# A change to a kernel

A Trainium2 kernel in raw Bass. Each change is traced through the code before it is run; then its result is given, and at the end why.

## The inputs

From the reference program:

~~~python
D_MODEL = 1024
BATCH = 1
SEQ = 512
DEPTH = 2
DEC_BATCH = 8
DEC_SEQ = 8
PAST_LEN = 4096
PAGE_SIZE = 128
N_MIXERS = 2
N_LAYERS_A = (DEPTH + 1) // 2
N_LAYERS_B = DEPTH // 2
PLE_DIM = 256
CONV_W = 4
D_RNN = 1536
N_BLOCKS_A = 6
BLOCK_A = D_RNN // N_BLOCKS_A
LRU_C = 8.0
INNER_M = 2 * D_MODEL
N_HEADS_M = 4
HEAD_DIM_M = INNER_M // N_HEADS_M
QKV_BLOCK = 4
N_QKV_BLOCKS = INNER_M // QKV_BLOCK
CHUNK_M = 64
D_FF = ((8 * D_MODEL + 3 * 256 - 1) // (3 * 256)) * 256
EPS = 1e-6
kernel_name = "hybrid_rglru_mlstm_decoder_step"
~~~

The reference program's inputs, by name, type and shape:

~~~text
x_prompt: float32 [1, 512, 1024]
x_sample: float32 [8, 8, 1024]
state_rglru_conv: float32 [1, 8, 3, 1536]
state_rglru_h: float32 [1, 8, 1536]
state_mlstm_conv: float32 [1, 8, 3, 2048]
state_mlstm_C: float32 [1, 8, 4, 512, 512]
state_mlstm_n: float32 [1, 8, 4, 512]
state_mlstm_m: float32 [1, 8, 4]
p_prompt: float32 [2, 1, 512, 256]
p_sample: float32 [2, 8, 8, 256]
norm_mix: float32 [2, 1024]
norm_ffn: float32 [2, 1024]
norm_final: float32 [1024]
rg_w_in: float32 [1, 1024, 3072]
rg_conv_w: float32 [1, 4, 1536]
rg_conv_b: float32 [1, 1536]
rg_w_r: float32 [1, 6, 256, 256]
rg_b_r: float32 [1, 1536]
rg_w_i: float32 [1, 6, 256, 256]
rg_b_i: float32 [1, 1536]
rg_lambda: float32 [1, 1536]
rg_w_out: float32 [1, 1536, 1024]
ml_w_in: float32 [1, 1024, 4096]
ml_conv_w: float32 [1, 4, 2048]
ml_conv_b: float32 [1, 2048]
ml_w_q: float32 [1, 512, 4, 4]
ml_w_k: float32 [1, 512, 4, 4]
ml_w_v: float32 [1, 512, 4, 4]
ml_w_gates: float32 [1, 6144, 8]
ml_b_gates: float32 [1, 8]
ml_norm: float32 [1, 2048]
ml_w_out: float32 [1, 2048, 1024]
ffn_w_up: float32 [2, 1024, 5632]
ffn_w_down: float32 [2, 2816, 1024]
ple_w_proj: float32 [2, 256, 1024]
ple_w_gate: float32 [2, 1024, 1024]
ple_b_gate: float32 [2, 1024]
~~~

## The kernel

This version passes the check below. Parts that the changes do not touch are left out, as marked.

~~~python
import itertools
from contextlib import ExitStack, contextmanager
import concourse.bass as bass
from concourse import mybir
F32 = mybir.dt.float32
F32R = mybir.dt.float32r
ALU = mybir.AluOpType
ACT = mybir.ActivationFunctionType
ds = bass.ds
P = 128
D_MODEL, SEQ, DEC_B, DEC_S = 1024, 512, 8, 8
N_STOK = DEC_B * DEC_S
GROUP_T = N_STOK // 2
T = SEQ + N_STOK
# ... lines 15 to 19 left out
CX, CR, CI, CF = D_MODEL // P, D_RNN // P, INNER // P, D_FF // P
# ... lines 21 to 81 left out
TOKEN_TILES = [(i * P, min(P, T - i * P)) for i in range(-(-T // P))]
# ... lines 83 to 110 left out
def hybrid_trunk(nc, I, O):
    ctx = ExitStack()
    with ctx:
# ... lines 114 to 118 left out
        def sem(name, credit=0):
            s = ctx.enter_context(nc.semaphore(name))
            credits[id(s)] = credit
            return s
# ... lines 123 to 129 left out
        X = sb("X", [P, CX, T])
# ... lines 131 to 133 left out
        IDENT = sb("IDENT", [P, P])
# ... lines 135 to 139 left out
        RSTD_COLS = sb("RSTD_COLS", [P, 8])
# ... lines 141 to 178 left out
        with ExitStack() as p1:
            above(p1, "weights1", 24)
            A_HI, A_LO = sb_in(p1, "A_HI", kb36, F32R), sb_in(p1, "A_LO", kb36, F32R)
            G_HI, G_LO = sb_in(p1, "G_HI", kb36, F32R), sb_in(p1, "G_LO", kb36, F32R)
            B_HI, B_LO = sb_in(p1, "B_HI", kb36, F32R), sb_in(p1, "B_LO", kb36, F32R)
            GATE = sb_in(p1, "GATE", [P, 2, T])
            GATED = sb_in(p1, "GATED", [P, 2, T])
            P_ROWS = sb_in(p1, "P_ROWS", [P, len(TOKEN_TILES), PLE])
            GAIN_ROW = sb_in(p1, "GAIN_ROW", [P, D_MODEL])
# ... lines 188 to 214 left out
        with ExitStack() as pj:
            above(pj, "weightsj", 24 + 36)
            P_PROJ = sb_in(pj, "P_PROJ", [P, CX, T])
        P_HI, P_LO = G_HI[:, CX - 2:CX, :], G_LO[:, CX - 2:CX, :]
        with ExitStack() as pf:
            above(pf, "weightsf", 24 + 70)
            Y_ROWS = sb_in(pf, "Y_ROWS", [P, len(TOKEN_TILES), D_MODEL])
        with ExitStack() as p2:
# ... lines 223 to 234 left out
            V_ROWS = sb_in(p2, "V_ROWS", [P, len(TOKEN_TILES), HD])
# ... lines 236 to 253 left out
        EXP_NEG_M, DEN, SCALE_F = SQUARE_SUM[:, 0, :], SQUARE_SUM[:, 1, :], SQUARES[:, 1, :]
# ... lines 255 to 262 left out
        ps = ctx.enter_context(nc.psum_tensor("ps", [P, 8, 512], F32))
# ... lines 264 to 271 left out
        x_loaded = [sem(f"x_loaded{i}") for i in range(len(TOKEN_TILES))]
# ... lines 273 to 287 left out
        gelu_done, s_ready, a_ready = sem("gelu_done"), sem("s_ready"), sem("a_ready")
        v_in, v_ready, scan_done = sem("v_in"), sem("v_ready"), sem("scan_done", FIRST)
        y_ready, y_hi, y_lo = sem("y_ready"), sem("y_hi"), sem("y_lo", FIRST)
        silu_done = sem("silu_done")
        p_loaded, pt_hi, pt_ready = sem("p_loaded"), sem("pt_hi"), sem("pt_ready")
# ... lines 293 to 298 stand in the diff
        rows_ready = sem("rows_ready")
        lo_rows, gate_sel = sem("lo_rows"), sem("gate_sel")
        piece_done = sem("piece_done")
        bank_freed = [sem(f"bank{i}_freed") for i in range(8)]
        wbd_ready, sel_ready, v_stack_in, k_stack_in = sem("wbd_ready"), sem("sel_ready"), sem("v_stack_in"), sem("k_stack_in")
# ... lines 304 to 313 left out
        states_out, xf_ready = sem("states_out"), sem("xf_ready")
# ... lines 315 to 320 left out
        def psum4(s):
            return ps[:, 4 * s:4 * s + 4, 0:HALF_T]
        def gelu_of(s):
            return GELU_T[:, :, :] if s < RG_N - 1 else XB_PAD[:, :, TAIL:TAIL + T]
# ... lines 325 to 330 stand in the diff
                    t[:, :, pre + SEQ:pre + SEQ + DEC_B * seg].rearrange("p m (b t) -> p m b t", b=DEC_B)[:, :, :, lead:lead + DEC_S])
        def tight(t):
            return t[:, :, 0:SEQ], t[:, :, SEQ:T].rearrange("p m (b t) -> p m b t", b=DEC_B)
        block = ctx.enter_context(nc.Block())
# ... lines 335 to 337 left out
        def _(sp):
# ... lines 339 to 342 left out
            def slab(src):
# ... lines 344 to 347 left out
                sp.dma_start(W_RAW[:, s], src).then_inc(raw_loaded[s], 16)
            for i, (t0, n) in enumerate(TOKEN_TILES):
                src = I["x_prompt"][0, t0:t0 + n, :] if t0 < SEQ else I["x_sample"].rearrange("b t d -> (b t) d")
                sp.dma_start(X_ROWS[0:n, i, :], src).then_inc(x_loaded[i], 16)
            rg_in, rg_wr, rg_wi, rg_out = I["rg_w_in"][0], I["rg_w_r"][0], I["rg_w_i"][0], I["rg_w_out"][0]
            def rg_slab(src, own, dve_own):
# ... lines 354 to 359 left out
                sp.dma_start(W_RAW[:, s], src).then_inc(raw_loaded[s], 16)
# ... lines 361 to 367 left out
            def rg_block_slab(n, src):
                own, dve_own = freed_by(n - 4) if n >= 4 else (n - 3, None)
                rg_slab(src, own, dve_own)
# ... lines 371 to 383 left out
            for s in range(RG_N + 1):
# ... lines 385 to 387 left out
                if s == 0:
                    for dst, src in late_rows:
                        sp.dma_start(dst, src).then_inc(rows_loaded, 16)
# ... lines 391 to 406 left out
            def ffn(layer):
                up, down = I["ffn_w_up"][layer], I["ffn_w_down"][layer]
                for g0, gn in GROUPS:
                    with loop(sp, gn // 2, {lo_t: 8}) as j:
                        for off in (0, D_FF):
                            for k in range(4):
                                slab(w_slab(up, k, ds(j * 256 + off + g0 * P, 256)))
                    ks = gn // 2
                    with loop(sp, 1 if ks % 2 else 2, {lo_t: ks * (4 if ks % 2 else 2)}) as j:
                        for m in range(4 if ks % 2 else 2):
                            for k in range(ks):
                                slab(w_slab(down, g0 // 2 + k, ds(j * 512 + m * 256, 256)))
# ... lines 419 to 468 left out
            def spread_rows(h):
# ... lines 470 to 475 left out
                for k, c0 in enumerate((SEQ, T + SEQ, 2 * T)):
# ... lines 477 to 513 left out
            sp.dma_start(GAIN_ROW[:, :], I["norm_final"].rearrange("(o d) -> o d", o=1).broadcast_to([P, D_MODEL])).then_inc(gain_loaded, 16)
            ffn(1)
            ple(1)
            sp.wait_ge(states_out, 4)
            for dst, src in ((O["rg_conv_s"].rearrange("l b t d -> (l b t) d"), RG_ROWS[0:24, :]),
# ... lines 519 to 522 left out
                             (O["ml_conv_p"].rearrange("l b t d -> (l b t) d"), ML_ROWS[24:27, :]),
                             (O["ml_n_s"].rearrange("l b h (k p) -> (l b h k) p", p=P), N_ROWS[:, 0, :]),
                             (O["ml_n_p"].rearrange("l b h (k p) -> (l b h k) p", p=P), N_ROWS[0:16, 1, :])):
                sp.dma_start(dst, src).then_inc(stored, 16)
            with nc.allow_non_contiguous_dma(reason="m, 36 numbers"):
# ... lines 528 to 534 stand in the diff
            sp.wait_ge(y_stored, 16 * len(TOKEN_TILES))
            for slot in range(CSLOTS):
                sp.wait_ge(c_stored[slot], 16 * len(range(slot, HALVES, CSLOTS)) + 16 * FIRST)
            for half in range(2):
                sp.wait_ge(cp_stored[half], 16 * HEADS)
        @block.gpsimd
        def _(pool):
# ... lines 542 to 557 left out
            pool.memset(IDENT[:, :], 0.0).then_inc(pool_step, 1)
            pool.wait_ge(pool_step, step.adv())
            pool.affine_select(out=IDENT[:, :], in_=IDENT[:, :], compare_op=ALU.not_equal, fill=1.0, base=0,
# ... lines 561 to 637 left out
            def g_lo(j, dst_h, dst_l, src):
                pool.tensor_tensor(dst_l[:, ds(j * 2, 2), :], src[:, :, :], dst_h[:, ds(j * 2, 2), :].bitcast(F32),
                                   ALU.subtract).then_inc(y_lo, 1)
            def ffn(gh=G_HI, gl=G_LO):
                for g, (g0, gn) in enumerate(GROUPS):
                    with loop(pool, gn // 2, {slabs: 8, ys: 1}) as j:
                        for k in range(8):
                            split_lo()
                        pool.wait_ge(y_hi, ys.adv())
                        g_lo(j, gh, gl, GATED)
                    ks = gn // 2
                    n = 4 if ks % 2 else 2
                    with loop(pool, 4 // n, {slabs: ks * n}) as j:
                        for k in range(ks * n):
                            split_lo()
# ... lines 653 to 655 left out
                misc.adv()
                next_norm()
                with loop(pool, 2, {slabs: 8}) as j:
                    body(j)
# ... lines 660 to 668 stand in the diff
                        split_lo()
            ffn()
            ple()
            def link(ins):
                ins.then_inc(pool_step, 1)
                pool.wait_ge(pool_step, step.adv())
# ... lines 675 to 677 left out
            def row_selectors():
                pool.memset(SEL_B[:, :], 1.0)
                link(pool.memset(LO_BITS[:, :, :], 1.0))
                for t, first, n in ((SEL_B[:, :], 0, 2 * DEC_S), (LO_BITS[:, 0, :], DEC_S, DEC_S), (LO_BITS[:, 1, :], 2 * DEC_S, DEC_S)):
                    keep(t, [[-32, 4]], -first, 1)
                    keep(t, [[32, 4]], first + n - 1, -1)
                link(pool.tensor_tensor(LO_BITS[:, :, 0:2], LO_BITS[:, :, 0:2], LO_BITS[:, :, 2:4], ALU.add))
                link(pool.tensor_tensor(LO_BITS[:, :, 0:1], LO_BITS[:, :, 0:1], LO_BITS[:, :, 1:2], ALU.add))
                pool.tensor_scalar(LO_ROWS[:, :].unsqueeze(2), LO_BITS[:, :, 0:1], -1.0, None, ALU.mult).then_inc(lo_rows, 1)
            def gate_selector():
                link(pool.memset(GATE_SEL[:, :], 0.0))
                strips = IDENT[:, :].rearrange("p (j x) -> p j x", j=4)
                sel = GATE_SEL[:, :].rearrange("p (a b) -> p a b", b=4)[:, 0:9:8, :]
                for j in range(4):
                    link(pool.tensor_tensor(sel, sel, strips[:, j, 0:8].rearrange("p (a b) -> p a b", b=4), ALU.add))
# ... lines 693 to 710 left out
            link(pool.tensor_tensor(GATE_W[:, :, 0:2, :], GATE_W[:, :, 0:2, :], GATE_W[:, :, 2:4, :], ALU.add))
            for k in range(4):
                split_lo()
            link(pool.tensor_tensor(GATE_W[:, :, 0, :], GATE_W[:, :, 0, :], GATE_W[:, :, 1, :], ALU.add))
            w = GATE_W[:, :, 0, :]
            pool.tensor_tensor(GATE_FOLD[:, 0:CI, 0:8], w[:, 0:CI], w[:, CI:2 * CI], ALU.add)
# ... lines 717 to 733 left out
            def v_stack(h):
                for g in range(2):
                    t0 = SEQ + g * GROUP_T
# ... lines 737 to 741 left out
            def key_tokens(h):
# ... lines 743 to 745 left out
                for g in range(2):
                    t0 = SEQ + g * GROUP_T
# ... lines 748 to 791 left out
        def _(act):
# ... lines 793 to 797 left out
            def link(ins):
                ins.then_inc(act_step, 1)
                act.wait_ge(act_step, step.adv())
            def split_hi():
# ... lines 802 to 810 left out
                act.activation(W_HI[:, s], W_RAW[:, s], ACT.Copy).then_inc(hi_ready, 1)
            def split_per(n):
                return {slabs: n, **{t: n // 4 for t in raw_t}}
            def prep(c0, gain, hi, norm=True):
                act.wait_ge(x_ready, xr.adv())
                stand_alone(act)
                for m in range(2):
                    if gain is None:
                        ins = act.activation(hi[:, ds(c0 + m, 1), :], X[:, ds(c0 + m, 1), :], ACT.Copy)
                    else:
                        ins = act.activation(hi[:, ds(c0 + m, 1), :], X[:, ds(c0 + m, 1), :], ACT.Copy,
                                             scale=VECS1[:, ds(gain + c0 + m, 1)])
                ins.then_inc(xn_hi, 1)
                if norm:
# ... lines 825 to 828 left out
                    act.activation(SQUARES[:, :, :], X[:, ds(c0, 2), :], ACT.Square).then_inc(sq_ready, 1)
            def std(s):
                uses[s].adv()
                act.wait_ge(misc_done, misc.adv() + FIRST)
                act.activation(RSTD[:, :].rearrange("p (h n) -> p h n", h=2), ps[:, 4 * s:4 * s + 2, 0:HALF_T], ACT.Sqrt,
                               bias=EPS_COL[:, :], scale=1.0 / D_MODEL).then_inc(psum_freed[s], 1)
# ... lines 835 to 847 left out
            for dst, src in vec_rows:
                act.dma_start(dst, src).then_inc(vec1_loaded, 16)
            def row_sums(i):
                t0, n = TOKEN_TILES[i]
                act.wait_ge(x_loaded[i], 16)
                act.activation(SQUARES[0:n, :, :].rearrange("p m t -> p (m t)")[:, 0:D_MODEL], X_ROWS[0:n, i, :], ACT.Square,
                               accum_out=RSTD_COLS[0:n, i:i + 1]).then_inc(sums_in, 1)
# ... lines 855 to 865 left out
            act.activation(LAM8[:, 1, :], LAM8[:, 0, :], ACT.Exp, scale=-1.0).then_inc(lam_e, 1)
# ... lines 867 to 872 left out
            def xc_split(s):
# ... lines 874 to 878 left out
                act.activation(XC_HI[:, :, SEQ:T].rearrange("p m (b t) -> p m b t", b=DEC_B),
                               x[:, :, XB0:XB0 + DEC_B * SEG].rearrange("p m (b t) -> p m b t", b=DEC_B)[:, :, :, 0:DEC_S],
                               ACT.Copy).then_inc(xc_hi, 1)
# ... lines 882 to 915 left out
            def y_split(b):
                act.wait_ge(y_ready, b + 1)
                act.activation(Y_HI[:, 2 * b:2 * b + 2, :], Y_F32[:, :, :], ACT.Copy).then_inc(y_hi, 1)
# ... lines 919 to 970 left out
            def ffn(last_out, gh):
                for g, (g0, gn) in enumerate(GROUPS):
                    with loop(act, gn // 2, {**split_per(8), jobs: 8, uses[0]: 1, uses[1]: 1, blk: 1}) as j:
                        for k in range(4):
                            split_hi()
                        b = blk.adv()
                        act.wait_ge(psum_freed[0], uses[0].adv())
                        stand_alone(act)
                        act.activation(GATE[:, :, :], GATE[:, :, :], ACT.Silu).then_inc(silu_done, 1)
                        for k in range(4):
                            split_hi()
                        jobs.adv(8)
                        uses[1].adv()
                        act.wait_ge(y_ready, b)
                        stand_alone(act)
                        act.activation(gh[:, ds(2 * j, 2), :], GATED[:, :, :], ACT.Copy).then_inc(y_hi, 1)
                    ks = gn // 2
                    n = 4 if ks % 2 else 2
                    lastg = g == len(GROUPS) - 1
                    if lastg:
                        act.wait_ge(misc_done, misc.adv() + FIRST)
                        act.activation(P_HI[:, :, 0:SEQ], ps[:, 0:4:2, 0:SEQ], ACT.Copy)
                        act.activation(P_HI[:, :, SEQ:T], ps[:, 1:4:2, 0:N_STOK], ACT.Copy).then_inc(pt_hi, 1)
                        uses[0].adv()
                    with loop(act, 4 // n, {**split_per(ks * n), jobs: ks * n, uses[0]: n // 2, uses[1]: n // 2,
                                            xr: n if lastg else 0}) as j:
                        for m in range(n):
                            for k in range(ks):
                                split_hi()
                            jobs.adv(ks)
                            uses[(m + lastg) % 2].adv()
                            if lastg:
                                prep(4 * j + 2 * m, None, last_out, norm=False)
            def project(P_PROJ):
                for m in range(4):
# ... lines 1006 to 1009 left out
                    act.activation(pair4(P_PROJ[:, 2 * m:2 * m + 2, :]), psum4(s), ACT.Copy).then_inc(psum_freed[s], 1)
            def gate(s, c, bias):
                return act.activation(GATE[:, c].rearrange("p (h n) -> p h n", h=2), psv[:, s, c, :, 0:HALF_T], ACT.Sigmoid,
                                      bias=VECS2[:, ds(bias, 1)])
            def ple(P_PROJ, gain, dst, acc0):
                project(P_PROJ)
# ... lines 1016 to 1031 left out
            def tile_sum(piece, i, src):
                n, k = TOKEN_TILES[i][1], sums_t.adv()
                if k > 2:
                    act.wait_ge(tile_sums, k - 2)
                act.activation(SQUARES[0:n, k % 2, 0:src.shape[-1]], src, ACT.Square, accum_out=ROW_SUMS[0:n, piece, i:i + 1]).then_inc(tile_sums, 1)
            def last_ple(P_PROJ):
                project(P_PROJ)
                act.wait_ge(x_ready, xr.now())
                for m in range(4):
# ... lines 1041 to 1043 left out
                    if m == 3:
                        for i in range(4):
                            act.wait_ge(gained, i + 1)
                            tile_sum(0, i, ps[:, 4 + i, :])
                        act.wait_ge(gained, 5)
                        tile_sum(0, 4, ps[0:N_STOK, 4, :])
                        for i, (t0, n) in enumerate(TOKEN_TILES):
                            act.wait_ge(gained, 6 + i // 2)
                            tile_sum(1, i, ps[0:n, 5 + i // 2, i % 2 * 2 * P:i % 2 * 2 * P + 2 * P])
                    act.wait_ge(slab_used, jobs.adv(4) + 2 * RING)
                    uses[s].adv()
                    if m:
                        act.wait_ge(xf_ready, m)
                    for c in range(2):
                        ins = gate(s, c, C_PB + 8 + 2 * m + c)
                        if m == 3:
                            ins.then_inc(last_gate, 1)
                    if m < 3:
                        ins.then_inc(psum_freed[s], 1)
# ... lines 1063 to 1075 stand in the diff
                if n:
                    act.wait_ge(conv_done, RG_N + n + FIRST)
                act.activation(XM_PAD[:, :, XB0:XB0 + DEC_B * SEG].rearrange("p m (b t) -> p m b t", b=DEC_B)[:, :, :, 0:TAIL],
                               ML_CONV_IN[:, 2 * n:2 * n + 2, :].rearrange("p m (b t) -> p m b t", b=DEC_B), ACT.Copy).then_inc(pads_ready, 1)
            def value(h, i):
                n, bank = TOKEN_TILES[i][1], at(h, f"v{i}")
                act.wait_ge(piece_done, DONE[h, f"v{i}"])
                act.activation(V_ROWS[0:n, i, :], ps[0:n, bank, :], ACT.Copy).then_inc(bank_freed[bank], 1)
            ml_pads(0)
            for n in range(8):
# ... lines 1086 to 1096 left out
                act.activation(mp, XM_PAD[:, :, TAIL:XB0], ACT.Copy)
                act.activation(ms, samples[:, :, :, TAIL:SEG], ACT.Copy).then_inc(xm_copied, 1)
                act.activation(ML_CONV_OUT[:, 2 * n:2 * n + 2, 0:24].rearrange("p m (b t) -> p m b t", b=DEC_B), samples[:, :, :, DEC_S:SEG], ACT.Copy)
                act.activation(ML_CONV_OUT[:, 2 * n:2 * n + 2, 24:27], XM_PAD[:, :, XB0 - TAIL:XB0], ACT.Copy).then_inc(tails_out, 1)
# ... lines 1101 to 1113 left out
            def query(h, c):
                bank = BANKS[h, "qt"][c]
                act.wait_ge(piece_done, DONE[h, "qt"])
                act.activation(Q_T[:, c, 0:SEQ], ps[:, bank, :], ACT.Copy).then_inc(bank_freed[bank], 1)
            def sample_columns(h, name, t):
                bank = at(h, name)
                act.wait_ge(piece_done, DONE[h, name])
                act.activation(t[:, :, SEQ:T], ps[:, bank, 0:4 * N_STOK].rearrange("p (c t) -> p c t", c=4), ACT.Copy)\
                    .then_inc(bank_freed[bank], 1)
            def value_stack(h):
# ... lines 1124 to 1126 left out
                for g in range(2):
                    ins = act.activation(V_STACK[:, g, :], ps[:, b0 + g, :], ACT.Copy, scale=V_NEG[:, g, h:h + 1])
                ins.then_inc(v_stack_hi, 1)
            def key_stack(h):
                act.wait_ge(piece_done, DONE[h, "st"])
                act.wait_ge(lo_rows, 1)
                for g, bank in enumerate(BANKS[h, "st"]):
                    ins = act.activation(KW_STACK[:, g, :], ps[:, bank, :], ACT.Copy, scale=LO_ROWS[:, 0:1])
                ins.then_inc(kw_hi, 1)
            def exps_(h):
                act.wait_ge(e_ready, h + 1)
                act.activation(PROBS[:, :], PROBS[:, :], ACT.Exp, scale=-1.0)
                act.activation(own_probs[h % 2], own_probs[h % 2], ACT.Exp, scale=-1.0).then_inc(exp_done, 1)
# ... lines 1140 to 1145 left out
            def prompt_values(h, v):
                bank = at(h, f"pv{v}")
                act.wait_ge(piece_done, DONE[h, f"pv{v}"])
                act.activation(XC[:, 4 * h + v, 0:SEQ], ps[:, bank, :], ACT.Copy).then_inc(bank_freed[bank], 1)
            def sample_values(h, g):
                act.wait_ge(piece_done, DONE[h, f"n{g}"])
                act.activation(NUM_ROWS[:, g, :], ps[:, 0, :], ACT.Copy).then_inc(bank_freed[0], 1)
# ... lines 1153 to 1155 left out
            def prompt_state(h, kc):
# ... lines 1157 to 1160 left out
                act.activation(C_PROMPT[:, kc, :], ps[:, bank, :], ACT.Copy).then_inc(bank_freed[bank], 1)
            def root_mean(h, name, t0, n):
                bank = at(h, name)
                act.wait_ge(bank_freed[bank], FREED[h, name, bank])
                act.activation(SCALE_F[:, t0:t0 + n], SCALE_F[:, t0:t0 + n], ACT.Sqrt).then_inc(sd_ready, 1)
            def square_denominators(h):
# ... lines 1167 to 1169 left out
                act.activation(SCALE_F, DEN, ACT.Square, scale=EPS ** 0.5).then_inc(den_squared, 1)
            def prompt_normaliser(h):
                bank = at(h, "cn")
                act.wait_ge(piece_done, DONE[h, "cn"])
                act.activation(N_PROMPT[:, h, :], ps[:, bank, 0:4], ACT.Copy).then_inc(bank_freed[bank], 1)
# ... lines 1175 to 1191 left out
            for hf in range(2):
                act.activation(SUMS[:, hf * HALF_T:hf * HALF_T + HALF_T], ps[:, 2 + hf, 0:HALF_T], ACT.Copy).then_inc(bank_freed[2 + hf], 1)
# ... lines 1194 to 1202 left out
            for g in range(2):
                t0 = SEQ + g * GROUP_T
# ... lines 1205 to 1266 left out
            for g in range(2):
# ... lines 1268 to 1271 left out
                with loop(act, 2, {**split_per(8), jobs: 8, uses[0]: 1, uses[1]: 1, blk: 2}) as j:
                    for m in range(2):
# ... lines 1274 to 1279 left out
                        act.activation(GATE[:, :, :], GATE[:, :, :], ACT.Sigmoid).then_inc(silu_done, 1)
                        act.wait_ge(y_ready, b)
                        stand_alone(act)
                        act.activation(B_HI[:, ds(4 * j + 2 * m, 2), :], GATED[:, :, :], ACT.Copy).then_inc(y_hi, 1)
# ... lines 1284 to 1300 left out
        def _(dve):
# ... lines 1302 to 1304 left out
            def link(ins):
                ins.then_inc(dve_step, 1)
                dve.wait_ge(dve_step, step.adv())
# ... lines 1308 to 1349 left out
            def x_columns(i, s):
                t0, n = TOKEN_TILES[i]
# ... lines 1352 to 1433 left out
            def rg_root(b):
                dve.wait_ge(a_ready, b + 1)
                flat = lambda t: t[:, :, :].rearrange("p m t -> p (m t)")
                dve.scalar_tensor_tensor(flat(TANH_T), flat(A_SQUARE), 1.0, flat(TANH_T), ALU.add, ALU.mult).then_inc(v_in, 1)
# ... lines 1438 to 1510 left out
            def add_squares_of_x(clear=None):
# ... lines 1512 to 1517 left out
                dve.tensor_tensor(SQUARE_SUM[:, :, :], SQUARE_SUM[:, :, :], SQUARES[:, :, :], ALU.add).then_inc(acc_ready, 1)
            def add_to_x(n_slabs, s, c0, ready):
                dve.wait_ge(slab_used, jobs.adv(n_slabs) + 2 * RING)
                xx = pair4(X[:, ds(c0, 2), :])
                dve.tensor_tensor(xx, xx, psum4(s), ALU.add).then_inc(psum_freed[s], 1)
# ... lines 1523 to 1532 left out
            def ffn(layer, hi, lo):
                for g, (g0, gn) in enumerate(GROUPS):
                    with loop(dve, gn // 2, {jobs: 8, uses[0]: 1, uses[1]: 1, blk: 1, ys: 1, step: 1}) as j:
                        b = blk.adv()
                        y = ys.adv()
                        dve.wait_ge(slab_used, jobs.adv(4) + 2 * RING)
                        dve.tensor_tensor(pair5(GATE[:, :, :]), psv[:, 0, :, :, 0:HALF_T], RB, ALU.mult).then_inc(psum_freed[0], 1)
                        uses[0].adv()
                        dve.wait_ge(slab_used, jobs.adv(4) + 2 * RING)
                        dve.wait_ge(silu_done, y)
                        dve.wait_ge(y_lo, b - 1 + FIRST)
                        link(dve.tensor_tensor(pair5(GATED[:, :, :]), psv[:, 1, :, :, 0:HALF_T], pair5(GATE[:, :, :]), ALU.mult))
                        dve.nop().then_inc(psum_freed[1], 1)
                        uses[1].adv()
                        dve.tensor_tensor(pair5(GATED[:, :, :]), pair5(GATED[:, :, :]), RB, ALU.mult).then_inc(y_ready, 1)
                    ks = gn // 2
                    n = 4 if ks % 2 else 2
                    last = g == len(GROUPS) - 1
                    if last:
                        dve.wait_ge(misc_done, misc.adv() + FIRST)
                        dve.wait_ge(pt_hi, layer + 1)
                        dve.tensor_tensor(P_LO[:, :, 0:SEQ], ps[:, 0:4:2, 0:SEQ], P_HI[:, :, 0:SEQ].bitcast(F32), ALU.subtract)
                        link(dve.tensor_tensor(P_LO[:, :, SEQ:T], ps[:, 1:4:2, 0:N_STOK], P_HI[:, :, SEQ:T].bitcast(F32), ALU.subtract))
                        dve.nop().then_inc(pt_ready, 1)
                        dve.nop().then_inc(psum_freed[0], 1)
                        uses[0].adv()
                    with loop(dve, 4 // n, {jobs: ks * n, uses[0]: n // 2, uses[1]: n // 2, hi_t: n if last else 0}) as j:
                        for m in range(n):
                            add_to_x(ks, (m + last) % 2, 4 * j + 2 * m, last)
                            if last:
                                xn_lo(4 * j + 2 * m, None, hi, lo)
            def ple(P_PROJ, gain, hi, lo):
# ... lines 1565 to 1568 left out
                with loop(dve, 2, {jobs: 8, uses[0]: 1, uses[1]: 1, hi_t: 2, step: 2, sq_sum: 2}) as j:
                    for m in range(2):
# ... lines 1571 to 1574 left out
                        link(dve.tensor_tensor(GATE[:, :, :], GATE[:, :, :], P_PROJ[:, ds(c0, 2), :], ALU.mult))
                        dve.tensor_tensor(X[:, ds(c0, 2), :], X[:, ds(c0, 2), :], GATE[:, :, :], ALU.add).then_inc(x_ready, 1)
# ... lines 1577 to 1580 left out
            def last_ple(P_PROJ):
# ... lines 1582 to 1585 left out
                for m in range(3):
# ... lines 1587 to 1589 left out
                    link(dve.tensor_tensor(GATE[:, :, :], GATE[:, :, :], P_PROJ[:, 2 * m:2 * m + 2, :], ALU.mult))
                    dve.tensor_tensor(X[:, 2 * m:2 * m + 2, :], X[:, 2 * m:2 * m + 2, :], GATE[:, :, :], ALU.add).then_inc(xf_ready, 1)
                dve.wait_ge(gain_loaded, 16)
                dve.wait_ge(turned, 1)
                for i in range(4):
                    dve.tensor_tensor(Y_ROWS[:, i, 0:4 * P], ps[:, 4 + i, :], GAIN_ROW[:, 0:4 * P], ALU.mult).then_inc(gained, 1)
                dve.wait_ge(turned, 2)
                dve.tensor_tensor(Y_ROWS[0:N_STOK, 4, 0:4 * P], ps[0:N_STOK, 4, :], GAIN_ROW[0:N_STOK, 0:4 * P], ALU.mult).then_inc(gained, 1)
                for i in (0, 2):
# ... lines 1599 to 1621 stand in the diff
            with loop(dve, 4, {jobs: 8, uses[0]: 1, uses[1]: 1, ml: 2, step: 6}) as j:
                for m in range(2):
                    c0 = 4 * j + 2 * m
                    n = ml.adv()
# ... lines 1626 to 1634 left out
            def v_stack_lo(h):
                dve.wait_ge(v_stack_hi, h + 1)
                for g, bank in enumerate(BANKS[h, "vs"]):
                    v = V_STACK[:, g, :]
                    dve.scalar_tensor_tensor(v, ps[:, bank, :], KEY_WEIGHTS[:, g, h:h + 1], v.bitcast(F32), ALU.mult, ALU.add)\
                        .then_inc(bank_freed[bank], 1)
            def k_stack_lo(h):
                dve.wait_ge(kw_hi, h + 1)
                for g, bank in enumerate(BANKS[h, "st"]):
                    k = KW_STACK[:, g, :]
                    dve.tensor_tensor(k, ps[:, bank, :], k.bitcast(F32), ALU.add).then_inc(bank_freed[bank], 1)
# ... lines 1646 to 1664 left out
            dve.tensor_scalar(F_ROW[:, :], F_ROW[:, :], GATE_BIAS[:, 1:2], None, ALU.add).then_inc(f_ready, 1)
            for c in range(4):
                key(0, c)
            dve.tensor_scalar(I_ROW[:, :].rearrange("p (h n) -> p h n", h=2), pg[0:4], GATE_BIAS[:, 0:1], None, ALU.add).then_inc(bank_freed[2], 1)
# ... lines 1669 to 1672 left out
            link(dve.tensor_tensor_scan(B_SUM[:, :], RUN_MASK[:, :], LOG_F[:, :], 0.0, ALU.mult, ALU.add))
# ... lines 1674 to 1677 left out
            link(dve.tensor_tensor_scan(MAX_ROW[:, :], RUN_NEG[:, :], A_START[:, :], 0.0, ALU.add, ALU.max))
            link(dve.tensor_tensor(M_ROW[:, :], B_SUM[:, :], MAX_ROW[:, :], ALU.add))
# ... lines 1680 to 1687 left out
            dve.tensor_scalar(HEAD_SEL[:, :], ONES[0:HEADS, :], IDENT[0:HEADS, 0:1], None, ALU.mult).then_inc(sel_ready, 1)
            def square_mean(h, name, c0, t0, n):
# ... lines 1690 to 1692 left out
                scale = SCALE_F[:, t0:t0 + n]
                dve.scalar_tensor_tensor(scale, ps[:, bank, c0:c0 + n], 1.0 / HD, scale, ALU.mult, ALU.add).then_inc(bank_freed[bank], 1)
            def normalise(h, t0, n, rooted):
                dve.wait_ge(sd_ready, rooted)
                scale = SCALE_F[:, t0:t0 + n]
# ... lines 1698 to 1758 left out
            def key_sums(h):
# ... lines 1760 to 1764 left out
                dve.tensor_tensor(SUMS[:, 0:SEQ], SUMS[:, 0:SEQ], K_WEIGHTED[:, 3, :], ALU.add).then_inc(k_sums, 1)
            def add_squares(h, sq, ready, out):
# ... lines 1767 to 1769 left out
                dve.tensor_tensor(sq[:, 0], sq[:, 0], sq[:, 3], ALU.add).then_inc(out, 1)
            def sample_denominators(h):
# ... lines 1772 to 1777 left out
                dve.tensor_tensor(nt, nt, ps[:, bank, N_STOK:N_STOK + 32].rearrange("p (k b) -> p k b", k=4), ALU.add).then_inc(bank_freed[bank], 1)
# ... lines 1779 to 1843 left out
            def states():
                for s, srcs in ((0, ((RG_ROWS[:, :].rearrange("p (b n) -> p b n", b=3), ps[0:36, 0:3, :]),)),
# ... lines 1846 to 1850 left out
                    for dst, src in srcs:
                        for half in range(2):
                            dve.wait_ge(cp_stored[half], 16 * HEADS)
                        dve.tensor_copy(dst, src).then_inc(states_out, 1)
# ... lines 1855 to 1857 left out
            for g in range(2):
                if g:
                    states()
                with loop(dve, 2, {jobs: 8, uses[0]: 1, uses[1]: 1, blk: 2, ys: 2}) as j:
                    for m in range(2):
# ... lines 1863 to 1866 left out
                        dve.tensor_tensor(pair5(GATE[:, :, :]), psv[:, m, :, :, 0:HALF_T], RB, ALU.mult).then_inc(psum_freed[m], 1)
# ... lines 1868 to 1888 left out
        def _(pe):
# ... lines 1890 to 1935 left out
            def x_rows(i, s):
                t0, n = TOKEN_TILES[i]
# ... lines 1938 to 1950 left out
            pe.transpose(ps[:, 4, 0:P], VEC_ROWS[:, 0, :], IDENT[:, :]).then_inc(misc_done, 1)
# ... lines 1952 to 1970 left out
            job(0, 4, chunks(A_HI, A_LO), between)
            job(1, 4, chunks(A_HI, A_LO))
            for s in range(1, RG_N):
                job(0, 4, chunks(A_HI, A_LO), own=True)
# ... lines 1975 to 1977 left out
                job(1, 4, chunks(A_HI, A_LO))
# ... lines 1979 to 1984 left out
            job(0, 6, chunks(Y_HI, Y_LO), y_wait, first=5)
            job(1, 6, chunks(Y_HI, Y_LO), y_wait, first=5)
# ... lines 1987 to 1989 left out
            def ffn(layer, hi, lo, gh, gl, acc, xn0):
                for g, (g0, gn) in enumerate(GROUPS):
                    last = g == len(GROUPS) - 1
                    if g == 0:
                        job(0, 4, chunks(hi, lo), starts(acc, xn0))
                        job(1, 4, chunks(hi, lo))
                    with loop(pe, gn // 2 - (g == 0), {slabs: 8, uses[0]: 1, uses[1]: 1}) as j:
                        for s in range(2):
                            job(s, 4, chunks(hi, lo))
                    ks = gn // 2
                    n = 4 if ks % 2 else 2
                    if last:
                        turn_in(layer)
                    with loop(pe, 4 // n, {slabs: ks * n, uses[0]: n // 2, uses[1]: n // 2}) as j:
                        for m in range(n):
                            job((m + last) % 2, ks, chunks(gh, gl), lambda i: pe.wait_ge(y_lo, y_done[0] + i + 1 + FIRST))
                    y_done[0] += ks
            def turn_in(layer):
                pe.wait_ge(p_loaded, 32 * (layer + 1))
                use(0)
                for c in range(2):
                    for i, (t0, n) in enumerate(TOKEN_TILES):
                        dst = ps[:, 2 * c, t0:t0 + n] if t0 < SEQ else ps[:, 2 * c + 1, 0:n]
                        ins = pe.transpose(dst, P_ROWS[0:n, i, c * P:c * P + P], IDENT[0:n, 0:n])
# ... lines 2014 to 2023 left out
            def turn_out(i, c, bank, c0):
                t0, n = TOKEN_TILES[i]
                return pe.transpose(ps[0:n, bank, c0:c0 + P], X[:, c, t0:t0 + n], IDENT[:, :])
            def last_ple(P_HI, P_LO, hi, lo, xn0):
# ... lines 2028 to 2030 left out
                def between(i):
                    if i == 1:
                        use(1)
                        pe.wait_ge(xf_ready, 2)
                        for t in range(4):
# ... lines 2036 to 2060 stand in the diff
            with loop(pe, 3, {slabs: 8, uses[0]: 1, uses[1]: 1}) as j:
                for s in range(2):
                    job(s, 4, chunks(B_HI, B_LO))
            taken = [0]
            def take(h, name):
# ... lines 2066 to 2072 left out
            def gates(src, base, groups, ready):
                for c0 in groups:
                    pe.wait_ge(ready, c0 // 2 + 2)
                    for hf in range(2):
                        for j in range(4):
                            ins = pe.matmul(ps[32 * j:32 * j + 32, 2 + hf, 0:HALF_T], GATE_FOLD[:, base + c0 + j, :],
                                            src[:, c0 + j, hf * HALF_T:hf * HALF_T + HALF_T],
                                            start=base + c0 == CI, stop=base + c0 == CI - 4)
                return ins
            def value(h, i):
                pe.wait_ge(wbd_ready, h + 1)
                (t0, n), bank = TOKEN_TILES[i], at(h, f"v{i}")
                take(h, f"v{i}")
                for c in range(4):
                    ins = pe.matmul(ps[0:n, bank, c * P:c * P + P], XM[:, 4 * h + c, t0:t0 + n], QKV_DIAG[:, 2, c, :], start=True, stop=True)
# ... lines 2088 to 2116 left out
            def sample_broadcasts():
                take(0, "sel2")
                for k, t in enumerate((MAX_ROW[:, SEQ:T], EXP_ROW[:, SEQ:T], OLD_W_ROW[:, :])):
                    ins = pe.matmul(ps[:, at(0, "sel2"), k * N_STOK:k * N_STOK + N_STOK], HEAD_SEL[:, :], t, start=True, stop=True)
                done(0, "sel2", ins)
            def sample_key_rows(h):
                take(h, "st")
                pe.wait_ge(k_stack_in, h + 1)
                for g, bank in enumerate(BANKS[h, "st"]):
# ... lines 2126 to 2330 left out
            def states():
# ... lines 2332 to 2342 left out
                pe.transpose(ps[:, 0, 0:P], N_SAMPLES[:, :, :, :].rearrange("p b h k -> p (b h k)"), IDENT[:, :]).then_inc(misc_done, 1)
                use(1)
                pe.transpose(ps[0:16, 4, 0:P], N_PROMPT[:, :, :].rearrange("p h k -> p (h k)"), IDENT[:, :]).then_inc(misc_done, 1)
            y0 = y_done[0]
            for g in range(2):
                if g:
                    states()
                if g == 0:
                    for b in range(4):
                        pe.wait_ge(bank_freed[b], max(n for (_, _, at), n in FREED.items() if at == b))
                    job(0, 4, chunks(A_HI, A_LO), lambda i: pe.wait_ge(xn_ready, 16 + i + 1))
# ... lines 2354 to 2379 left out
    arrays, ins, outs = {}, {}, {}
# ... lines 2381 to 2383 left out
        ins[name] = nc.dram_tensor(f"in_{name}_dram", a.shape, _mybir.dt.from_np(a.dtype), kind="ExternalInput").ap()
# ... lines 2385 to 2389 left out
~~~

## The check

Each version is built for the chip and then run in the instruction-level simulator with its race detector on. The run must end, and the outputs must be finite and agree with the reference within bounds. A version can fail by a data race, a semaphore race, a deadlock, NaN or inf, wrong values, a read of memory that it has not written, or a refusal by the build. The simulator fills memory that was never written with NaN and refuses most reads of bytes that still belong to an earlier tile.

## Change 1, to the kernel above

~~~diff
--- before.py
+++ after.py
@@ -293,6 +293,7 @@
         stored, y_stored, y_tile = sem("stored"), sem("y_stored"), [sem(f"y_tile{i}") for i in range(len(TOKEN_TILES))]
         gain_loaded, turned, gained, tile_sums = sem("gain_loaded"), sem("turned"), sem("gained"), sem("tile_sums")
         last_gate, total_ready, last_root, last_rstd = sem("last_gate"), sem("total_ready"), sem("last_root"), sem("last_rstd")
+        last_gated = sem("last_gated")
         wqkv_loaded, wgr_loaded, et_ready = sem("wqkv_loaded"), sem("wgr_loaded"), sem("et_ready")
         xm_copied, xc_silu = sem("xm_copied"), sem("xc_silu")
         f_ready, ln_ready, t1_ready, er_ready, iws_in = sem("f_ready"), sem("ln_ready"), sem("t1_ready"), sem("er_ready"), sem("iws_in")
@@ -325,6 +326,7 @@
         ROW_SUMS = SQUARE_SUM[:, 0, 0:15].rearrange("p (k i) -> p k i", k=3)
         ROW_TOTAL = SQUARE_SUM[:, 0, 16:21]
         EARLY = 6 * P
+        LAST_BANKS = (4, 5, 6, 7, 0)
         RB = RSTD[:, :].rearrange("p (h n) -> p h n", h=2).unsqueeze(1).broadcast_to([P, 2, 2, HALF_T])
         def padded(t, width, seg, lead, pre):
             return (t[:, :, pre:pre + SEQ],
@@ -528,7 +530,7 @@
                 sp.dma_start(O["ml_m_p"].rearrange("l b h -> h (l b)"), M_OUT[:, 0:1]).then_inc(stored, 16)
                 sp.dma_start(O["ml_m_s"].rearrange("l b h -> h (l b)"), M_OUT[:, 1:1 + DEC_B]).then_inc(stored, 16)
             for i, (t0, n) in enumerate(TOKEN_TILES):
-                sp.wait_ge(y_tile[i], 2)
+                sp.wait_ge(y_tile[i], 2 if i in (0, 4) else 1)
                 dst = O["y_prompt"][0, t0:t0 + n, :] if t0 < SEQ else O["y_sample"].rearrange("b t d -> (b t) d")
                 sp.dma_start(dst, Y_ROWS[0:n, i, :]).then_inc(y_stored, 16)
             sp.wait_ge(stored, 16 * 10)
@@ -660,9 +662,6 @@
             def last_ple():
                 for k in range(4 + 16):
                     split_lo()
-                pool.wait_ge(gained, 8)
-                pool.wait_ge(last_rstd, 1)
-                pool.tensor_scalar(Y_ROWS[:, 3, 0:EARLY], Y_ROWS[:, 3, 0:EARLY], RSTD_COLS[:, 3:4], None, ALU.mult).then_inc(y_tile[3], 1)
             def body(j):
                 for m in range(2):
                     for k in range(4):
@@ -1063,13 +1062,14 @@
                 act.activation(RSTD_COLS[:, 7:8], EPS_COL[:, :], ACT.Sqrt)
                 for i, (t0, n) in enumerate(TOKEN_TILES):
                     act.wait_ge(turned, 3 + i)
-                    tile_sum(2, i, ps[0:n, i, 0:2 * P])
+                    tile_sum(2, i, ps[0:n, LAST_BANKS[i], 0:2 * P])
                 act.wait_ge(total_ready, 1)
                 act.activation(RSTD_COLS[:, 0:5], ROW_TOTAL, ACT.Sqrt, bias=EPS_COL[:, :], scale=1.0 / D_MODEL).then_inc(last_root, 1)
                 act.wait_ge(last_rstd, 1)
-                for i in (0, 2, 4):
+                for i, c0 in ((0, 4 * P), (2, 0), (4, 4 * P)):
                     n = TOKEN_TILES[i][1]
-                    act.activation(Y_ROWS[0:n, i, 0:EARLY], Y_ROWS[0:n, i, 0:EARLY], ACT.Copy, scale=RSTD_COLS[0:n, i:i + 1]).then_inc(y_tile[i], 1)
+                    act.wait_ge(gained, 9 + i)
+                    act.activation(Y_ROWS[0:n, i, c0:], Y_ROWS[0:n, i, c0:], ACT.Copy, scale=RSTD_COLS[0:n, i:i + 1]).then_inc(y_tile[i], 1)
             ffn(A_HI, G_HI)
             ple(P_PROJ, G_MIX + 8, B_HI, 3)
             def ml_pads(n):
@@ -1599,23 +1599,29 @@
                     dve.tensor_tensor(Y_ROWS[:, i:i + 2, 4 * P:EARLY], ps[:, 5 + i // 2, :].rearrange("p (i c) -> p i c", i=2),
                                       GAIN_ROW[:, 4 * P:EARLY].unsqueeze(1).broadcast_to([P, 2, 2 * P]), ALU.mult).then_inc(gained, 1)
                 dve.tensor_tensor(Y_ROWS[0:N_STOK, 4, 4 * P:EARLY], ps[0:N_STOK, 7, 0:2 * P], GAIN_ROW[0:N_STOK, 4 * P:EARLY], ALU.mult).then_inc(gained, 1)
-                for c in range(2):
-                    dve.wait_ge(last_gate, c + 1)
-                    link(dve.tensor_tensor(GATE[:, c, :], GATE[:, c, :], P_PROJ[:, 6 + c, :], ALU.mult))
-                    dve.tensor_tensor(X[:, 6 + c, :], X[:, 6 + c, :], GATE[:, c, :], ALU.add).then_inc(xf_ready, 1)
+                dve.wait_ge(last_gate, 1)
+                link(dve.tensor_tensor(GATE[:, 0, :], GATE[:, 0, :], P_PROJ[:, 6, :], ALU.mult))
+                dve.wait_ge(last_gate, 2)
+                dve.tensor_tensor(GATE[:, 1, :], GATE[:, 1, :], P_PROJ[:, 7, :], ALU.mult).then_inc(last_gated, 1)
+                dve.tensor_tensor(X[:, 6, :], X[:, 6, :], GATE[:, 0, :], ALU.add).then_inc(xf_ready, 1)
                 dve.wait_ge(tile_sums, 10)
                 link(dve.tensor_tensor(ROW_TOTAL, ROW_SUMS[:, 0, :], ROW_SUMS[:, 1, :], ALU.add))
+                def late_gain(i):
+                    n = TOKEN_TILES[i][1]
+                    dve.wait_ge(tile_sums, 11 + i)
+                    dve.tensor_tensor(Y_ROWS[0:n, i, EARLY:], ps[0:n, LAST_BANKS[i], 0:2 * P], GAIN_ROW[0:n, EARLY:], ALU.mult).then_inc(gained, 1)
+                for i in range(4):
+                    late_gain(i)
                 dve.wait_ge(tile_sums, 15)
                 dve.tensor_tensor(ROW_TOTAL, ROW_TOTAL, ROW_SUMS[:, 2, :], ALU.add).then_inc(total_ready, 1)
+                late_gain(4)
                 dve.wait_ge(last_root, 1)
                 dve.reciprocal(RSTD_COLS[:, 0:5], RSTD_COLS[:, 0:5]).then_inc(last_rstd, 1)
                 dve.wait_ge(last_rstd, 1)
-                for i, (t0, n) in enumerate(TOKEN_TILES):
-                    dve.scalar_tensor_tensor(Y_ROWS[0:n, i, EARLY:], ps[0:n, i, 0:2 * P], RSTD_COLS[0:n, i:i + 1],
-                                             GAIN_ROW[0:n, EARLY:], ALU.mult, ALU.mult).then_inc(y_tile[i], 1)
-                    if i == 1:
-                        dve.tensor_scalar(Y_ROWS[:, 1, 0:EARLY], Y_ROWS[:, 1, 0:EARLY], RSTD_COLS[:, 1:2], None, ALU.mult).then_inc(y_tile[1], 1)
-            ffn(0, A_HI, A_LO)
+                dve.wait_ge(gained, 13)
+                for i, c1 in ((0, 4 * P), (1, 8 * P), (3, 8 * P), (4, 4 * P)):
+                    n = TOKEN_TILES[i][1]
+                    dve.tensor_scalar(Y_ROWS[0:n, i, 0:c1], Y_ROWS[0:n, i, 0:c1], RSTD_COLS[0:n, i:i + 1], None, ALU.mult).then_inc(y_tile[i], 1)
             ple(P_PROJ, G_MIX + 8, B_HI, B_LO)
             ml = Tally()
             link(dve.memset(XM_PAD[:, :, 0:TAIL], 0.0))
@@ -2036,25 +2042,33 @@
                             for c in range(4):
                                 ins = turn_out(t, c, 4 + t, c * P)
                         ins.then_inc(turned, 1)
-                    if i == 3:
+                    if i == 2:
                         pe.wait_ge(xf_ready, 3)
-                        pe.wait_ge(tile_sums, 4)
+                        pe.wait_ge(tile_sums, 1)
                         for c in range(4):
                             turn_out(4, c, 4, c * P)
                         for t in range(5):
+                            if t % 2 == 0:
+                                pe.wait_ge(tile_sums, 2 + t // 2)
                             for c in range(2):
                                 ins = turn_out(t, 4 + c, 5 + t // 2, t % 2 * 2 * P + c * P)
                         ins.then_inc(turned, 1)
                 job(0, 4, chunks(hi, lo), between)
-                pe.wait_ge(last_gate, 2)
+                def add_columns(i, src, first):
+                    t0, n = TOKEN_TILES[i]
+                    pe.matmul(ps[0:n, LAST_BANKS[i], P:2 * P], src[:, t0:t0 + n], IDENT[:, :], start=first, stop=not first, skip_group_check=True)
                 pe.wait_ge(tile_sums, 10)
-                for c in range(2):
-                    pe.wait_ge(xf_ready, 4 + c)
-                    for t in range(5):
-                        ins = turn_out(t, 6 + c, t, c * P)
-                        if c:
-                            ins.then_inc(turned, 1)
-            ffn(0, A_HI, A_LO, G_HI, G_LO, 4, 4)
+                pe.wait_ge(gained, 8)
+                for i in range(5):
+                    if i == 4:
+                        pe.wait_ge(last_gate, 1)
+                    add_columns(i, X[:, 7, :], True)
+                pe.wait_ge(last_gated, 1)
+                for i in range(5):
+                    add_columns(i, GATE[:, 1, :], False)
+                pe.wait_ge(xf_ready, 4)
+                for i in range(5):
+                    turn_out(i, 6, LAST_BANKS[i], 0).then_inc(turned, 1)
             ple(P_HI, P_LO, A_HI, A_LO, 8)
             job(0, 4, chunks(B_HI, B_LO), starts(8, 12))
             job(1, 4, chunks(B_HI, B_LO))
~~~

### Trace

1. Hunks, in diff order.
- Semaphores: `last_gated` added.
- Views: `LAST_BANKS = (4, 5, 6, 7, 0)` added.
- SP store loop: waits for 2 on `y_tile[0]` and `y_tile[4]`, for 1 on the others.
- Pool `last_ple`: the wait on `gained` 8, the wait on `last_rstd` and the scaling of tile 3 are removed.
- ACT `last_ple`: late sums read `LAST_BANKS[i]`; scaling covers (0, 512:), (2, 0:), (4, 512:) behind `gained` 9 + i.
- DVE `last_ple`: gate products are split, `late_gain` is added and scaling is rearranged. The body line `ffn(0, A_HI, A_LO)` after it is deleted.
- PE `last_ple`: `between` moves from i == 3 to i == 2, the `add_columns` matmuls are new, transposes go to `LAST_BANKS`. The body line `ffn(0, A_HI, A_LO, G_HI, G_LO, 4, 4)` is deleted.

2. Store counts. Tile 0 gets one increment from ACT (512:1024) and one from DVE (0:512), so 2. Tile 4 is the same. Tile 1 gets one from DVE (0:1024), tile 3 one from DVE, tile 2 one from ACT. The SP waits of 2, 1, 1, 1, 2 match. The column ranges of the shared tiles are disjoint, and the removed Pool write of tile 3 is covered by DVE's c1 = 8 * P.

3. `gained` counts. Before the late part there are 4 + 1 + 2 + 1 = 8. `late_gain(i)` then makes 9 + i. ACT's wait of 9 + i for tiles 0, 2, 4 is 9, 11, 13, each the exact count after that tile's product. DVE waits for 13 before reading its own products back, so the same-engine read after write, which the Trainium skill says the pipeline drain does not make safe (VectorE page), is held by a semaphore.

4. Does `late_gain` collide with ACT in the same bank? ACT's `tile_sum(2, i, ...)` reads bank `LAST_BANKS[i]` and increments `tile_sums` to 11 + i. DVE waits for that value before its read, so the two readers are ordered bank by bank.

5. New PE writes into 4, 5, 6, 7, 0. Banks 4 to 7 were read by DVE (`gained` 8) and ACT (`tile_sums` 10); both waits precede `add_columns`. Bank 0 still holds the projection for c = 0, which gate c = 0 reads; PE waits `last_gate` 1 before i == 4. Banks 0 and 1 are c = 0, so bank 0 has no other reader. This closes.

6. Arithmetic of columns P:2P. The first matmul puts tile i of X[:, 7, :], transposed by IDENT, with `start=first`. The second adds GATE[:, 1, :] with start false, after `last_gated` 1. Between them other matmuls touch other banks only, so the accumulate bits of the bank stay set. The transpose of chunk 6 comes after the group and goes to columns 0:P; clearing bits leaves data intact. X[:, 7, :] is never updated, but nothing printed reads it afterwards. The new sum is right.

7. `between` at i == 2. The first turn into bank 4 waits `tile_sums` 1. For t = 0, 2, 4 the banks are 5, 6, 7 and the waits 2, 3, 4; ACT's tile sum i reads bank 4 + i only after `gained` i + 1, so DVE's read is also finished. Closed.

8. Now the two deleted body lines. Are they replaced elsewhere? In the DVE hunk, new lines after `last_rstd` are `dve.wait_ge(gained, 13)`, the `for`, `n = ...` and `dve.tensor_scalar(...)`, then the context line `ple(P_PROJ, G_MIX + 8, B_HI, B_LO)`. Counting the hunk: old 3 + 4 + 2 + 2 + 3 + 6 + 3 = 23, new 3 + 5 + 2 + 6 + 2 + 1 + 3 + 4 + 3 = 29. Both agree with `-1599,23 +1599,29`, so the deletion is real. In the PE hunk the added block ends with `turn_out(i, 6, LAST_BANKS[i], 0).then_inc(turned, 1)`, followed by `ple(P_HI, P_LO, A_HI, A_LO, 8)`. No `ffn(0, ...)` remains on either engine in the printed lines.

9. Who still runs layer 0's FFN? Pool: `ffn()` then `ple()` stands unchanged. ACT: `ffn(A_HI, G_HI)` then `ple(P_PROJ, G_MIX + 8, B_HI, 3)` stands. SP's `def ffn(layer)` supplies its slabs; the call for layer 0 is in left-out lines, but none of those are changed. So three engines keep the phase and two skip it.

10. Run ACT, first trip of g = 0, j = 0. It splits four slabs, then meets `act.wait_ge(psum_freed[0], uses[0].adv())`, which asks for the freeing of this trip's use of slot 0. Formerly DVE gave it: `dve.tensor_tensor(pair5(GATE[:, :, :]), ..., RB, ALU.mult).then_inc(psum_freed[0], 1)` inside DVE's `ffn`. That instruction is no longer issued for layer 0.

11. Could PE and DVE, now in `ple`, satisfy it by accident? The project phase uses slots through PE jobs, and its results are freed by ACT: `act.activation(pair4(P_PROJ[...]), psum4(s), ACT.Copy).then_inc(psum_freed[s], 1)`, inside ACT's `project`, which comes after ACT's `ffn`. So a third project job on PE needs its slot freed by an ACT instruction queued behind ACT's own wait. ScalarE's queue is strict FIFO by the Trainium skill's PSUM page, so nothing passes the wait. DVE's `ple` products come after the project jobs, so DVE stands on `slab_used`.

12. The other inputs of `ple` fail too. `pt_ready` is incremented only in DVE's `ffn`, `xn_lo` for the last group also runs there, and P_ROWS is turned only by `turn_in(layer)` in PE's `ffn`. ACT's `act.wait_ge(y_ready, b)` and its `prep`, which waits on `x_ready`, likewise need DVE's products and additions. PE's own waits at the head of `ple` are in left-out lines (2014 to 2023). Whether PE stops there or after two jobs is not shown, but either way ACT's wait stays unmet.

13. Could another class come first? If PE did not wait on `pt_ready`, it might read P_HI and P_LO, the last chunks of G_HI and G_LO, early. `pt_ready` exists to order just that read, and its waiter is unseen, so this is only possible. The circular wait of steps 10 and 11 holds on every schedule.

14. Weighing. The reworked tail of `last_ple` holds up in counts, banks and arithmetic. The missing layer 0 FFN on VectorE and TensorE leaves ScalarE, Pool and the weight stream in a phase with no partner: ScalarE would wait for `psum_freed[0]` while TensorE and VectorE wait on the projection it has not reached. The forecast is a hang, with a race or unwritten read in `ple` as the remote alternative.

Verdict before the run: it deadlocks (chance of passing: 2 in 100).

### Result

The version deadlocked.

~~~text
DeadlockException: Deadlock detected!
simulate(): machine quiescent with 8 timeline(s) still parked — deadlock:
  Core 0: ACT waits for PE, PE waits for DVE, DVE waits for ACT.
  The program has branches, so an instruction said to be still to come may never run.
  Core 0: ACT is stuck at I-3854 (Activation, kernel.py:832): misc_done (Sem110) is 9 and must be >= 10. PE I-10740 (Matmult, kernel.py:1930) would add 1, but comes 387 instructions after I-10314, where PE is stuck; 6 more instructions would add to it.
  Core 0: PE is stuck at I-10314 (EventSemaphore, just before kernel.py:1921): pt_ready (Sem153) is 0 and must be >= 1. DVE I-7980 (EventSemaphore, just after kernel.py:1555) would add 1, but comes 639 instructions after I-6608, where DVE is stuck.
  Core 0: DVE is stuck at I-6608 (Reciprocal, kernel.py:1347): psum1_freed (Sem109) is 19 and must be >= 20. ACT I-3854 (Activation, kernel.py:832) would add 1, but ACT is stuck at it; 23 more instructions would add to it.
  Core 0: PL is stuck at I-2298 (TensorTensor, kernel.py:555): hi_ready (Sem104) is 88 and must be >= 89. ACT I-3872 (Activation, kernel.py:810) would add 1, but comes 8 instructions after I-3854, where ACT is stuck; 195 more instructions would add to it.
  Core 0: SP is stuck at I-252 (EventSemaphore, just before kernel.py:350): lo_ready (Sem105) is 72 and must be >= 73. PL I-2298 (TensorTensor, kernel.py:555) would add 1, but PL is stuck at it; 195 more instructions would add to it.
~~~

## Trying a fix

Step 8 found the deletions and step 12 `pt_ready`, 0 of 1. ACT stops before step 10's wait, in `std`: `misc_done` 9 of 10, likely PE's sum from `starts(4, 4)`. DVE's reciprocal needs that ACT's `psum1_freed` 20. Repair: both `ffn(0, ...)` calls before `ple`.

~~~diff
--- before.py
+++ after.py
@@ -1623,4 +1623,5 @@
                     n = TOKEN_TILES[i][1]
                     dve.tensor_scalar(Y_ROWS[0:n, i, 0:c1], Y_ROWS[0:n, i, 0:c1], RSTD_COLS[0:n, i:i + 1], None, ALU.mult).then_inc(y_tile[i], 1)
+            ffn(0, A_HI, A_LO)
             ple(P_PROJ, G_MIX + 8, B_HI, B_LO)
             ml = Tally()
@@ -2070,4 +2071,5 @@
                 for i in range(5):
                     turn_out(i, 6, LAST_BANKS[i], 0).then_inc(turned, 1)
+            ffn(0, A_HI, A_LO, G_HI, G_LO, 4, 4)
             ple(P_HI, P_LO, A_HI, A_LO, 8)
             job(0, 4, chunks(B_HI, B_LO), starts(8, 12))
~~~

The restored calls issue layer 0's products, `pt_ready` and the jobs that ACT, Pool and SP still serve, so the cycle opens. The new tail runs for the first time: `gained` reaches 13, `turned` 7, `y_tile` the stored counts, and the accumulation into columns P:2P ends before the transpose clears its bits. A left-out waiter for `xf_ready` 5 or an unseen bank reader is the remaining risk, and looks small. Chance of passing: 89 in 100.

The patched version passed the check.

The pass confirms that both restored calls cure the fault, and shows the reworked `last_ple` running to its end with outputs within bounds; the patched version was not run on a chip. Of the change only the two deletions are given up. The two calls were not tested apart. The cause rests on left-out lines where it places ACT "before step 10's wait", since no call of `std` is printed, and where it names `starts(4, 4)`, marked likely.

## Why change 1 failed

The deciding rule is from the code: each wait needs its partner's increment to be reachable, so a phase has to be called on every engine that takes part in it. Before the change, the two `ffn(0, ...)` calls on the Vector engine and TensorE matched the sides that SP, Pool and ScalarE keep. A chip would hang too: the Trainium skill lists unsatisfiable semaphore waits as a cause of hangs.

The trace in hindsight. The verdict before the run was right. Step 8 decided it: both deletions are real, and step 9 shows the other engines keeping the phase.

Step 10, "then meets `act.wait_ge(psum_freed[0], uses[0].adv())`", is false: ACT stops in `std`, on `misc_done`. Step 11, "DVE stands on `slab_used`", is false: it waits for `psum1_freed`. Step 14, "TensorE and VectorE wait on the projection", is false: TensorE waits for `pt_ready`, VectorE for `psum1_freed`. Its "ScalarE would wait for `psum_freed[0]`" is false as in step 10. Step 13, "The circular wait of steps 10 and 11 holds on every schedule", is false as well: the cycle that formed runs over `misc_done`, `pt_ready` and `psum1_freed`.

Step 11's third project job rested on left-out lines. The result settles the doubts of steps 12 and 13: TensorE does stop on `pt_ready`. The patched version keeps the reworked `last_ple`, which steps 2 to 7 cleared.

To carry over. When a diff rewrites the end of a per-engine routine, compare the phase calls after it on every engine: a call dropped on some engines only leaves the others' semaphore waits without their increments.
